# A change to a kernel

A Trainium2 kernel in raw Bass for eight cores. Each change is traced through the code before it is run; then its result is given, and at the end why.

## The inputs

From the reference program:

~~~python
D_MODEL = 1024
BATCH = 1
SEQ = 512
DEPTH = 2
CHUNK = 64
SC_WIDTH = D_MODEL // 2
SC_KERNEL = 3
GLA_HEADS = 4
GLA_DK = D_MODEL // 2 // GLA_HEADS
GLA_DV = D_MODEL // GLA_HEADS
GLA_RANK = 16
GLA_GATE_NORM = 16.0
CF_KERNEL = 31
MLP_HIDDEN = 4 * D_MODEL
EPS = 1e-6
GLA_KEY = GLA_HEADS * GLA_DK
GLA_VAL = GLA_HEADS * GLA_DV
AB_SPLIT = (SC_WIDTH, SC_WIDTH, SC_WIDTH, GLA_KEY, GLA_KEY, GLA_VAL, GLA_VAL, GLA_RANK)
AB_IN = sum(AB_SPLIT)
AB_MIX = SC_WIDTH + GLA_VAL
kernel_name = "hybrid_shortconv_gla_conformer_trunk"
_drawn_inputs = setup_inputs
def setup_inputs(seed: int = 0) -> dict:
    key = jax.random.key(seed)
    ks = iter(jax.random.split(key, 32))
    ne = (DEPTH + 1) // 2
    no = DEPTH // 2
    D = D_MODEL
    def nrm(shape, scale):
        return jax.random.normal(next(ks), shape, jnp.float32) * scale
    def gain(shape):
        return 1.0 + nrm(shape, 0.02)
    return {
        "x": nrm((BATCH, SEQ, D), 1.0),
        "norm_mix_pre": gain((DEPTH, D)),
        "norm_mix_post": gain((DEPTH, D)),
        "norm_mlp_pre": gain((DEPTH, D)),
        "norm_mlp_post": gain((DEPTH, D)),
        "ab_w_in": nrm((ne, D, AB_IN), D ** -0.5),
        "gla_w_gk2": nrm((ne, GLA_RANK, GLA_KEY), GLA_RANK ** -0.5),
        "gla_b_gk2": nrm((ne, GLA_KEY), 0.01),
        "sc_w_conv": nrm((ne, SC_KERNEL, SC_WIDTH), SC_KERNEL ** -0.5),
        "gla_norm_g": gain((ne, GLA_DV)),
        "ab_w_out": nrm((ne, AB_MIX, D), AB_MIX ** -0.5),
        "cf_w_pw1": nrm((no, D, 2 * D), D ** -0.5),
        "cf_b_pw1": nrm((no, 2 * D), 0.01),
        "cf_w_dw": nrm((no, CF_KERNEL, D), CF_KERNEL ** -0.5),
        "cf_b_dw": nrm((no, D), 0.01),
        "cf_ln_g": gain((no, D)),
        "cf_ln_b": nrm((no, D), 0.01),
        "cf_w_pw2": nrm((no, D, D), D ** -0.5),
        "cf_b_pw2": nrm((no, D), 0.01),
        "mlp_w1": nrm((DEPTH, D, MLP_HIDDEN), D ** -0.5),
        "mlp_w2": nrm((DEPTH, MLP_HIDDEN, D), MLP_HIDDEN ** -0.5),
    }
def setup_inputs(seed=0):
    import zlib
    import numpy as np
    out = dict(_drawn_inputs(seed))
    spreads = {}
    factors = {'norm_mix_post': 2.914,
     'norm_mlp_pre': 3.347,
     'norm_mlp_post': 10.866,
     'gla_b_gk2': 8.0,
     'gla_norm_g': 5.177,
     'cf_b_pw1': 8.0,
     'cf_b_dw': 5.486,
     'cf_ln_g': 24.762,
     'cf_ln_b': 49.831,
     'cf_b_pw2': 35.471}
    for name, (base, spread) in spreads.items():
        noise = np.random.default_rng([zlib.crc32(name.encode()), seed]).standard_normal(out[name].shape)
        drawn = base * np.exp(spread * noise) if base else spread * noise
        out[name] = __import__('jax').numpy.asarray(drawn.astype(out[name].dtype))
    for name, factor in factors.items():
        out[name] = (out[name] * factor).astype(out[name].dtype)
    return out
~~~

## The kernel

This version passes the check below. Parts that the changes do not touch are left out, as marked.

~~~python
from contextlib import ExitStack
import concourse.bass as bass
import numpy as np
from concourse import mybir
NCORES = 8
P = 128
D = 1024
SEQ = 512
KT = D // P
OWN = SEQ // NCORES
W = P
TILES = SEQ // P
WIN = TILES - 1
HEADS = 4
DK = D // 2 // HEADS
DV = D // HEADS
RANK = 16
QUAD = 32
RANK_ROWS = 2 * QUAD + RANK
KEY = HEADS * DK
SCW = D // 2
GATE_NORM = 16.0
CF_K = 31
HALO = CF_K - 1
CONV_IN = OWN + HALO
HID = 4 * D
HT = HID // P
EPS = 1e-6
LEVELS = 7
HALF = P // 2
CK = 4
CN = 512
CHUNK = CK * CN
STAGES = [("in_proj", 18), ("out_proj", 6), ("up0", 16), ("down0", 16), ("pw1", 8), ("pw2", 4), ("up1", 16), ("down1", 16)]
# ... lines 35 to 38 left out
CHUNKS = _at
RAW = 7
SPLIT = 4
AHEAD = SPLIT - 1
WHOLE_FROM, OWN_FROM = FIRST["pw1"], FIRST["pw2"]
LATE_CHUNKS = [20, 21, 27] + [WHOLE_FROM + RAW + 3 + n for n in range(SPLIT)] + [OWN_FROM + RAW + 3 + SPLIT + n for n in range(3)] + [OWN_FROM + 21, OWN_FROM + 22]
LATE_KB = [16, 24, 32] + [None] * SPLIT + [44, 52, 68, 0, 8]
LATE_SLOTS = {chunk: RAW + n for n, chunk in enumerate(LATE_CHUNKS)}
FROM_HI, FROM_TAPS, FROM_CONV = RAW + 3, RAW + 3 + SPLIT, RAW + 6 + SPLIT
def _slots():
    order, held, out = [(s, None) for s in range(RAW)], {}, []
    for i in range(CHUNKS):
        slot, before = (LATE_SLOTS[i], None) if i in LATE_SLOTS else order.pop(0)
        order.append((slot, i))
        held[slot] = held.get(slot, 0) + 1
        out.append((slot, held[slot], before))
    return out
SLOTS = _slots()
POOL_TAPS = 12
GROUPS = ["k", "q", "sc_x", "sc_c", "sc_b", "v0", "v1", "gate0", "gate1"]
GROUP_COL = {"sc_x": 0, "sc_b": SCW, "sc_c": 2 * SCW, "q": 3 * SCW, "k": 3 * SCW + KEY,
             "v0": 3 * SCW + 2 * KEY, "v1": 3 * SCW + 2 * KEY + CN,
             "gate0": 3 * SCW + 2 * KEY + D, "gate1": 3 * SCW + 2 * KEY + D + CN}
LR_COL = 3 * SCW + 2 * KEY + 2 * D
GROUP_BANK = {"q": 7, "sc_x": 1, "sc_c": 2, "sc_b": 3, "v0": 0, "v1": 1, "gate0": 0, "gate1": 1}
VEC_SIZES = [("mix_pre", 2 * KT), ("mix_post", 2 * KT), ("mlp_pre", 2 * KT), ("mlp_post", 2 * KT),
# ... lines 65 to 70 left out
NVEC = _at
def build(nc, stream, x_t, x_tok, w_lr_in, w_gk2, b_gk2, vecs, squares, masks, halo_valid, b_pw2_rows, out_t):
    fp32, f32r, u8 = mybir.dt.float32, mybir.dt.float32r, mybir.dt.uint8
    ALU, ACT = mybir.AluOpType, mybir.ActivationFunctionType
    ctx = ExitStack()
    with ctx:
        def sb(name, shape, dt=fp32):
            return ctx.enter_context(nc.sbuf_tensor(name, shape, dt))
        def sem(name):
            return ctx.enter_context(nc.semaphore(name))
        raw, w_lo = [], []
        for i in range(RAW):
            with nc.sbuf_tensor(f"w_lo{i}", [P, CHUNK], f32r) as low_part:
                w_lo.append(low_part)
            raw.append(sb(f"raw{i}", [P, CHUNK]))
        w_hi, raw_hi = [], []
        for i in range(SPLIT):
            with nc.sbuf_tensor(f"w_hi{i}", [P, CHUNK], f32r) as high_part:
# ... lines 89 to 100 left out
        r_idle = sb("r_idle", [P, 1])
        arena_kb = 106
        def place(name, kb, shape, dt=fp32):
            with ExitStack() as below:
                if kb:
                    below.enter_context(nc.sbuf_tensor(name + "_below", [P, kb * 256], fp32))
                return below.enter_context(nc.sbuf_tensor(name, shape, dt))
        xk = place("xk", 0, [P, TILES - 1, D])
        xk_win = place("xk_win", 76, [P, D])
        hx_lo = place("hx_lo", 12, [P, TILES, KT, P], f32r)
        hx_hi = place("hx_hi", 28, [P, TILES, KT, P], f32r)
        xt = place("xt", 44, [P, TILES, KT, P])
        g_tok = place("g_tok", 60, [P, TILES, KEY])
        softp = place("softp", 68, [P, TILES, KEY])
        kd = place("kd", 76, [P, TILES - 1, KEY])
# ... lines 116 to 128 left out
        k_lv = place("k_lv", 95, [P, HEADS, P])
        scores = place("scores", 97, [P, HEADS, P])
        b_gk = place("b_gk", 86, [P, KEY])
        w_lr = place("w_lr", 102, [P, KT, RANK_ROWS])
        wgk2_hl = place("wgk2_hl", 88, [RANK_ROWS, KEY], f32r)
        lr_hl = place("lr_hl", 90, [RANK_ROWS, SEQ], f32r)
        wgk2 = place("wgk2", 92, [RANK_ROWS, KEY])
        junk = place("junk", 68, [P, D])
        sc_x = place("sc_x", 99, [P, SCW])
        sc_p = place("sc_p", 101, [P, SCW])
        sc_b = place("sc_b", 103, [P, SCW])
# ... lines 140 to 176 left out
        ctx.enter_context(nc.sbuf_tensor("arena", [P, arena_kb * 256], fp32))
        ps = ctx.enter_context(nc.psum_tensor("ps", [P, 8, 512], fp32))
# ... lines 179 to 181 left out
        after = sq_const[:, 3 * P:4 * P]
        all_g = sq_const[:, 4 * P:5 * P]
        pair = sq_const[:, 5 * P:6 * P]
        fold = sq_const[:, 5 * P:5 * P + OWN]
        def vcol(name, c):
            return vec[:, VEC[name] + c:VEC[name] + c + 1]
        def vcols(name, c, n, m):
            return vec[:, VEC[name] + c:VEC[name] + c + n].rearrange("p (a i) -> p a i", i=1).broadcast_to([P, n, m])
        eps = vcol("eps", 0)
# ... lines 191 to 195 left out
        s_lr_in = sem("s_lr_in")
        s_gk_in = sem("s_gk_in")
        s_bgk_in = sem("s_bgk_in")
        s_xt = [sem(f"s_xt{i}") for i in range(4)]
        s_xk = [sem(f"s_xk{i}") for i in range(TILES)]
        s_raw = [sem(f"s_raw{i}") for i in range(len(raw))]
        s_out = sem("s_out")
        s_hi = sem("s_hi")
        s_lo = sem("s_lo")
        s_used = sem("s_used")
        s_hx_hi = sem("s_hx_hi")
# ... lines 207 to 216 left out
        s_zeroed = sem("s_zeroed")
        s_x_copied = sem("s_x_copied")
        s_w_lr_gained = sem("s_w_lr_gained")
        s_lr_ps = sem("s_lr_ps")
        s_lr_hi = sem("s_lr_hi")
        s_lr_lo = sem("s_lr_lo")
        s_gk_abs = sem("s_gk_abs")
        s_g_12 = sem("s_g_12")
        s_k_out = sem("s_k_out")
        s_gk_ps = sem("s_gk_ps")
# ... lines 227 to 308 left out
        UP = (FIRST["up0"], FIRST["up1"])
        DOWN = (FIRST["down0"], FIRST["down1"])
        OUT, PW1, PW2 = FIRST["out_proj"], FIRST["pw1"], FIRST["pw2"]
        ENDS = [dict(last=(OUT + 3, OUT + 5), bank=(2, 3), gain=("mix_post", 0), pre=("mlp_pre", 0), bias=None, n=W),
                dict(last=(DOWN[0] + 7, DOWN[0] + 15), bank=(0, 1), gain=("mlp_post", 0), pre=("mix_pre", KT), bias=None, n=W),
                dict(last=(PW2 + 1, PW2 + 3), bank=(2, 3), gain=("mix_post", KT), pre=("mlp_pre", KT), bias="b_pw2", n=OWN),
                dict(last=(DOWN[1] + 7, DOWN[1] + 15), bank=(0, 1), gain=("mlp_post", KT), pre=None, bias=None, n=OWN)]
        def mlp_group(i, lag):
            for layer in range(2):
                g, odd = divmod(i - lag - UP[layer] - 1, 2)
                if not odd and 0 <= g < 8:
                    return layer, g
            return None
        def x_tokens(n):
            return x[:, :, W - n:]
        def squares_of(n):
            return flat(sq[:, :, :])[:, 0:KT * n].rearrange("p (a n) -> p a n", n=n)
        def products_of(g, t0, t1):
            buf, first = prod[g % 2], 0
            if g == 3:
                on_pool = t0 >= CF_K - POOL_TAPS
                buf, first = prod_last[on_pool], on_pool * (CF_K - POOL_TAPS)
            return buf[:, :, (t0 - first) * OWN:(t1 - first) * OWN]
# ... lines 332 to 344 left out
        VE_TAPS = CF_K - POOL_TAPS
        def tap_ranges(g):
            return ((0, VE_TAPS),) if g < 2 else ((0, VE_TAPS // 2), (VE_TAPS // 2, VE_TAPS))
        def parts_done(g):
            return sum(2 * len(tap_ranges(before)) for before in range(g))
        def at_level(lv):
            s = P >> lv
            return s, s // 2, halves(flat(b_t[:, :, :]), s)
        @block.sync
        def _(sp):
            def load(i):
                slot, _, before = SLOTS[i]
                if before is not None:
                    sp.wait_ge(s_used, before + 1)
                elif slot >= FROM_CONV:
                    sp.wait_ge(s_used, OWN_FROM + 4)
                elif slot >= FROM_TAPS:
                    sp.wait_ge(s_tap_sums_ps, 2)
                    sp.wait_ge(s_tap_sums, 4)
                elif slot >= FROM_HI:
                    sp.wait_ge(s_used, WHOLE_FROM)
                elif slot >= RAW:
                    sp.wait_ge(s_used, GROUPS.index("gate0") * 2)
                    if slot == RAW + 2:
                        sp.wait_ge(s_mix_lo, 5)
                sp.dma_start(raw[slot][:, :], stream[i]).then_inc(s_raw[slot], 16)
                if i == PW1 - RAW:
                    sp.wait_ge(s_b_rows_zero, 1)
                    sp.dma_start(b_rows[0:OWN, :], b_pw2_rows).then_inc(s_b_rows, 16)
            sp.dma_start(vec[:, :], vecs).then_inc(s_vec, 16)
            sp.dma_start(w_lr[:, :, :], w_lr_in).then_inc(s_lr_in, 16)
            for j in range(4):
                sp.dma_start(xt[:, :, 2 * j:2 * j + 2, :], x_t[:, :, 2 * j:2 * j + 2, :]).then_inc(s_xt[j], 16)
                if j == 0:
                    load(0)
            load(1)
            sp.dma_start(wgk2[:, :], w_gk2).then_inc(s_gk_in, 16)
            for t in range(TILES):
                sp.dma_start(xk[:, t, :] if t < WIN else xk_win[:, :], x_tok[t]).then_inc(s_xk[t], 16)
            sp.dma_start(b_gk[:, :], b_gk2).then_inc(s_bgk_in, 16)
            sp.dma_start(sq_const[:, :], squares).then_inc(s_const, 16)
            sp.dma_start(mask_in[:, :], masks).then_inc(s_mask, 16)
            sp.dma_start(valid[:, :], halo_valid).then_inc(s_mask, 16)
            for i in range(2, CHUNKS):
                load(i)
            for half in range(2):
                sp.wait_ge(s_x_new, 3 * KT + 4 * half + 4)
                sp.dma_start(out_t[:, 4 * half:4 * half + 4, :], x[:, 4 * half:4 * half + 4, W - OWN:]).then_inc(s_out, 16)
            sp.wait_ge(s_out, 32)
        @block.gpsimd
        def _(pool):
            X_COPY = GROUPS.index("sc_b") * 2 + 2
            nc.gpsimd.memset(scores[:, :, :], 0.0).then_inc(s_zeroed, 1)
            nc.gpsimd.memset(k_lv[:, :, :], 0.0).then_inc(s_zeroed, 1)
            pool.wait_ge(s_gates, 2)
            nc.gpsimd.tensor_tensor(g_12[:, :], g_tok[:, 1, :], g_tok[:, 2, :], ALU.add).then_inc(s_g_12, 1)
            pool.wait_ge(s_used, X_COPY)
            for j in range(4):
                pool.wait_ge(s_xt[j], 16)
            nc.gpsimd.tensor_copy(x[:, :, :], xt[:, WIN, :, :]).then_inc(s_x_copied, 1)
            pool.wait_ge(s_mix_lo, 5)
            nc.gpsimd.memset(b_rows[:, :], 0.0).then_inc(s_b_rows_zero, 1)
            for g in range(4):
                pool.wait_ge(s_u_masked, g + 1)
                if g == 2:
                    pool.wait_ge(s_tap_sums, 2)
                for m in range(2):
                    tap_products(nc.gpsimd, g, m, CF_K - POOL_TAPS, CF_K).then_inc(s_prod_p, 1)
        @block.scalar
        def _(act):
            def split(i):
                if i >= WHOLE_FROM:
                    return
                slot, times, _ = SLOTS[i]
                act.wait_ge(s_raw[slot], 16 * times)
                if i >= SPLIT:
                    act.wait_ge(s_used, i - SPLIT + 1)
                nc.scalar.activation(w_hi[i % SPLIT][:, :], raw[SLOTS[i][0]][:, :], ACT.Copy).then_inc(s_hi, 1)
            act.wait_ge(s_vec, 16)
            for kt in range(KT):
                if kt == 2:
                    split(0)
                act.wait_ge(s_xt[kt // 2], 16)
                nc.scalar.activation(hx_hi[:, :, kt, :], xt[:, :, kt, :], ACT.Copy, scale=vcol("mix_pre", kt)).then_inc(s_hx_hi, 1)
            for i in range(1, AHEAD - 1):
                split(i)
            act.wait_ge(s_lr_ps, 1)
            nc.scalar.activation(lr_hl[:, :], ps[0:RANK_ROWS, 4, :], ACT.Copy).then_inc(s_lr_hi, 1)
            act.wait_ge(s_gk_in, 16)
            nc.scalar.activation(wgk2_hl[:, :], wgk2[:, :], ACT.Copy).then_inc(s_lr_hi, 1)
            for t in range(TILES):
                act.wait_ge(s_xk[t], 16)
                src = xk[:, t, :] if t < WIN else xk_win[:, :]
                if t:
                    act.wait_ge(s_x_squares, t)
                nc.scalar.activation(junk[:, :], src, ACT.Square, accum_out=r4[:, t:t + 1]).then_inc(s_x_squares, 1)
                if t < WIN:
                    act.wait_ge(s_hx_lo, KT)
                    nc.scalar.activation(xk_hi[:, t, :], src, ACT.Copy).then_inc(s_xk_hi, 1)
            act.wait_ge(s_x_squares, TILES)
            nc.scalar.activation(r4[:, :], r4[:, :], ACT.Sqrt, bias=eps, scale=1.0 / D).then_inc(s_x_root, 1)
            split(AHEAD - 1)
            def mixer(i):
                if i == 2:
                    act.wait_ge(s_used, 2)
                    act.wait_ge(s_x_rms, 1)
                    for t in range(1, TILES):
                        dst = kd[:, t, :] if t < WIN else k_tok[:, :]
                        nc.scalar.activation(dst, ps[:, t, :], ACT.Copy, scale=r4[:, t:t + 1]).then_inc(s_k_out, 1)
                if i == 4:
                    act.wait_ge(s_k_t_ps, 1)
                    nc.scalar.activation(flat(k_t[:, :, :]), ps[:, 4, :], ACT.Copy).then_inc(s_k_t, 1)
                    act.wait_ge(s_q_t_ps, 1)
                    nc.scalar.activation(flat(q_t[:, :, :]), ps[:, 5, :], ACT.Copy).then_inc(s_q_t, 1)
                if i == 6:
                    act.wait_ge(s_b_ps, 1)
                    nc.scalar.activation(flat(b_t[:, :, :]), ps[:, 4, :], ACT.Copy).then_inc(s_b_t, 1)
                    for t in range(TILES - 1):
                        act.wait_ge(s_decay_ps, t + 1)
# ... lines 464 to 510 left out
            def softplus(i):
                if i == 1:
                    act.wait_ge(s_gk_abs, TILES)
                    nc.scalar.activation(softp[:, :, :], softp[:, :, :], ACT.Exp, scale=-1.0).then_inc(s_softplus, 1)
                if i == 2:
                    act.wait_ge(s_softplus, 1)
                    for half in range(2):
                        at = slice(2 * half, 2 * half + 2)
                        nc.scalar.activation(softp[:, at, :], softp[:, at, :], ACT.Ln, bias=1.0).then_inc(s_softplus, 1)
# ... lines 520 to 560 left out
            def end_x(i):
                for n, e in enumerate(ENDS):
                    if i == e["last"][1] + 1 and e["pre"]:
                        for m in range(KT):
                            act.wait_ge(s_x_new, KT * n + m + 1)
                            dst = (hx_hi[:, WIN, m, :], h_whole[:, m, :], h_own[:, m, :])[n]
                            nc.scalar.activation(dst, x_tokens(e["n"])[:, m, :], ACT.Copy, scale=vcol(e["pre"][0], e["pre"][1] + m)).then_inc(s_h_hi, 1)
                        src = x_tokens(e["n"]).rearrange("p a (r n) -> p a r n", r=1).broadcast_to([P, KT, W // e["n"], e["n"]])
                        dst = squares_of(W).rearrange("p a (r n) -> p a r n", n=e["n"])
                        nc.scalar.activation(dst, src, ACT.Square).then_inc(s_h_squares, 1)
# ... lines 571 to 583 left out
            def conv_gates(i):
                for g in range(4):
                    if i == (PW1 + 2 * g + 3 if g < 3 else PW2):
                        act.wait_ge(s_pw1_turned, g + 1)
                        for m in range(2):
                            if g:
                                act.wait_ge(s_glu, 2 * (g - 1) + m + 1)
                            nc.scalar.activation(sg[:, m, :], ps[:, 4 + g % 2, (2 + m) * CONV_IN:(3 + m) * CONV_IN], ACT.Sigmoid,
                                                 bias=vcol("b_pw1", KT + 2 * g + m)).then_inc(s_glu_gate, 1)
# ... lines 593 to 618 left out
        def _(dve):
            def split(i):
                if i >= WHOLE_FROM:
                    return
                dve.wait_ge(s_hi, i + 1)
                nc.vector.tensor_tensor(w_lo[SLOTS[i][0]][:, :], raw[SLOTS[i][0]][:, :], w_hi[i % SPLIT][:, :].bitcast(fp32),
                                        ALU.subtract).then_inc(s_lo, 1)
            dve.wait_ge(s_vec, 16)
            dve.wait_ge(s_lr_in, 16)
            nc.vector.tensor_tensor(w_lr[:, :, :], w_lr[:, :, :], vcols("mix_pre", 0, KT, RANK_ROWS), ALU.mult).then_inc(s_w_lr_gained, 1)
            for kt in range(KT):
                if kt == 2:
                    split(0)
                dve.wait_ge(s_hx_hi, kt + 1)
                nc.vector.scalar_tensor_tensor(hx_lo[:, 1:, kt, :], xt[:, 0:WIN, kt, :], vcol("mix_pre", kt),
                                               hx_hi[:, 0:WIN, kt, :].bitcast(fp32), ALU.mult, ALU.subtract)
                nc.vector.scalar_tensor_tensor(hx_lo[:, 0, kt, :], xt[:, WIN, kt, :], vcol("mix_pre", kt),
                                               hx_hi[:, WIN, kt, :].bitcast(fp32), ALU.mult, ALU.subtract).then_inc(s_hx_lo, 1)
            for i in range(1, AHEAD - 1):
                split(i)
            dve.wait_ge(s_lr_hi, 2)
            at = slice(QUAD, QUAD + RANK)
            nc.vector.tensor_tensor(lr_hl[at, :], ps[at, 4, :], lr_hl[at, :].bitcast(fp32), ALU.subtract).then_inc(s_lr_lo, 1)
            at = slice(2 * QUAD, 2 * QUAD + RANK)
            nc.vector.tensor_tensor(wgk2_hl[at, :], wgk2[at, :], wgk2_hl[at, :].bitcast(fp32), ALU.subtract).then_inc(s_lr_lo, 1)
            for t in range(TILES - 1):
                dve.wait_ge(s_xk_hi, t + 1)
                nc.vector.tensor_tensor(xk_lo[:, t, :], xk[:, t, :], xk_hi[:, t, :].bitcast(fp32), ALU.subtract).then_inc(s_xk_lo, 1)
            rw = r4[:, WIN:WIN + 1]
            def mixer(i):
                if i == 1:
# ... lines 650 to 653 left out
                    for t in range(TILES):
                        dve.wait_ge(s_gk_ps, t + 1)
                        nc.vector.scalar_tensor_tensor(g_tok[:, t, :], ps[:, 4 + t, :], r4[:, t:t + 1], b_gk[:, :],
                                                       ALU.mult, ALU.add).then_inc(s_gk, 1)
                        dve.wait_ge(s_gk, t + 1)
                        nc.vector.scalar_tensor_tensor(softp[:, t, :], g_tok[:, t, :], -1.0, g_tok[:, t, :], ALU.mult, ALU.max).then_inc(s_gk_abs, 1)
                if i == 2:
                    dve.wait_ge(s_used, 2)
                    nc.vector.tensor_scalar(kd[:, 0, :], ps[:, 0, :], r4[:, 0:1], None, ALU.mult).then_inc(s_k_first_out, 1)
                if i == 3:
# ... lines 664 to 728 left out
                        nc.vector.scalar_tensor_tensor(g_lo[:, kt, :], ps[:, 5 + kt % 2, :], vcol("mix_pre", kt),
                                                       g_hi[:, kt, :].bitcast(fp32), ALU.mult, ALU.subtract).then_inc(s_g_lo, 1)
                if i == 10:
                    dve.wait_ge(s_used, 10)
                    nc.vector.tensor_scalar(sc_b[:, :], ps[:, 3, :], rw, None, ALU.mult).then_inc(s_ev["sc_b"], 1)
# ... lines 734 to 813 left out
                        def low(m):
                            gain = vcol(e["pre"][0], e["pre"][1] + m)
                            dve.wait_ge(s_h_hi, KT * n + m + 1)
                            nc.vector.scalar_tensor_tensor(hx_lo[:, 0, m, :], x_tokens(tok)[:, m, :], gain, hx_hi[:, WIN, m, :].bitcast(fp32),
                                                           ALU.mult, ALU.subtract).then_inc(s_h_lo, 1)
# ... lines 819 to 841 left out
            def z_out(i):
                at = mlp_group(i, 1)
                if at and at[0] == 1:
                    g = at[1]
                    dve.wait_ge(s_used, i)
                    dve.wait_ge(s_h_rms, 3)
                    nc.vector.tensor_scalar(z_tok[:, g % 2, :], ps[:, g % 4, :], r_tok[:, :], None, ALU.mult).then_inc(s_z_ready, 1)
# ... lines 849 to 919 left out
        def _(pe):
            WARM_START, WARM_END, WARM_NORM = 8, 8, 6
            def keep_warm(n, bank, of=ident):
                for _ in range(n):
                    nc.tensor.matmul(ps[:, bank, 0:P], of, of, start=True, stop=True)
            def wait_chunk(i):
                if i >= WHOLE_FROM:
                    slot, times, _ = SLOTS[i]
                    pe.wait_ge(s_raw[slot], 16 * times)
                    return
                pe.wait_ge(s_lo, i + 1)
            def cols(i, a, part, c=0, n=CN):
                return (w_hi[i % SPLIT], w_lo[SLOTS[i][0]])[part][:, a * CN + c:a * CN + c + n]
            def product(out, hi, lo, i, a, start, stop, c=0, n=CN):
                nc.tensor.matmul(out, hi, cols(i, a, 0, c, n), start=start, stop=False)
                nc.tensor.matmul(out, lo, cols(i, a, 0, c, n), start=False, stop=False)
                return nc.tensor.matmul(out, hi, cols(i, a, 1, c, n), start=False, stop=stop)
            def product_own(bank, of, i, a, kt, n):
                at = slice(OWN * (kt % 2), OWN * (kt % 2) + OWN)
                return nc.tensor.matmul(ps[at, bank, :], of, raw[SLOTS[i][0]][:, a * CN:(a + 1) * CN], start=kt < 2, stop=kt >= n - 2)
            h_hi = lambda kt: hx_hi[:, WIN, kt, :]
            h_lo = lambda kt: hx_lo[:, 0, kt, :]
            def mixer_before(i):
                if i == 0:
                    pe.wait_ge(s_vec, 16)
                    keep_warm(WARM_START, 7, of=vec[:, 0:P])
                    pe.wait_ge(s_w_lr_gained, 1)
                    for kt in range(KT):
                        pe.wait_ge(s_xt[kt // 2], 16)
                        last = nc.tensor.matmul(ps[0:RANK_ROWS, 4, :], w_lr[:, kt, :], xt[:, :, kt, :], start=kt == 0, stop=kt == KT - 1)
                    last.then_inc(s_lr_ps, 1)
                if i == 1:
                    pe.wait_ge(s_lr_lo, 2)
                    for t in range(TILES):
                        nc.tensor.matmul(ps[:, 4 + t, :], lr_hl[:, t * P:(t + 1) * P], wgk2_hl[:, :], start=True, stop=True).then_inc(s_gk_ps, 1)
                if i == 4:
                    pe.wait_ge(s_const, 16)
                    pe.wait_ge(s_k_out, WIN)
                    pe.wait_ge(s_gk, TILES)
                    for hd in range(HEADS):
# ... lines 960 to 1032 left out
            def in_proj(i):
# ... lines 1034 to 1040 left out
                for a in range(CK):
                    kt = CK * j + a
                    edge = dict(start=kt == 0, stop=kt == KT - 1)
                    if name == "k":
                        pe.wait_ge(s_hx_lo, kt + 1)
                        for t in range(TILES):
                            last = product(ps[:, t, :], hx_hi[:, t, kt, :], hx_lo[:, (t + 1) % TILES, kt, :], i, a, **edge)
                        continue
                    last = product(ps[:, GROUP_BANK[name], :], h_hi(kt), h_lo(kt), i, a, **edge)
                    if name in ("v0", "v1"):
                        pe.wait_ge(s_g_lo, KT)
                        if name == "v1" and kt == 0:
                            pe.wait_ge(s_ev["sc_c"], 1)
                            pe.wait_ge(s_ev["sc_b"], 1)
                        for h in range(2):
                            hd = 2 * (name == "v1") + h
# ... lines 1057 to 1060 left out
            def out_proj(i):
                half, k0 = ((0, 0), (1, 0), (0, 4), (0, 8), (1, 4), (1, 8))[i - OUT]
                if k0 == 0:
                    pe.wait_ge(s_mix_lo, 1)
                    pe.wait_ge(s_state, HEADS)
                else:
                    pe.wait_ge(s_mix_lo, 1 + 2 * (k0 // 4))
                for a in range(CK):
                    last = product(ps[:, 2 + half, :], mix_hi[:, k0 + a, :], mix_lo[:, k0 + a, :], i, a,
                                   start=k0 + a == 0, stop=k0 + a == 11)
                return last
# ... lines 1072 to 1085 left out
            def up(layer, i):
                g, j = divmod(i - UP[layer], 2)
                if j == 0 and g >= 4:
                    pe.wait_ge(s_z_ready, 8 * layer + g - 3)
                return from_h(i, g % 4, j, 2 * layer)
            def down(layer, i):
                half, c = divmod(i - DOWN[layer], 8)
                if c == 0:
                    pe.wait_ge(s_z_ready, 8 * layer + 5 + half)
                pe.wait_ge((s_mid_lo, s_mid_hi)[layer], 8 * layer + c + 1)
                for a in range(CK):
                    kt = CK * c + a
                    if layer == 0:
                        last = product(ps[:, half, :], mid_hi[:, kt, :], mid_lo[:, kt, :], i, a, kt == 0, kt == HT - 1)
                    else:
                        last = product_own(half, mid_own[:, kt, :], i, a, kt, HT)
                return last
            def pw1(i):
                g, j = divmod(i - PW1, 2)
                return from_h(i, (g + 2) % 4, j, 1)
            def pw2(i):
                half, j = divmod(i - PW2, 2)
                pe.wait_ge(s_silu, j + 1)
                pe.wait_ge(s_pw1_out, 4)
                for a in range(CK):
                    kt = CK * j + a
                    last = product_own(2 + half, act_d[:, kt, :], i, a, kt, KT)
                return last
# ... lines 1114 to 1139 left out
                    def sums(bank, of, c0, c1):
                        for c in range(c0, c1, 2):
                            last = nc.tensor.matmul(ps[:, bank, 0:2 * OWN], ones, flat(of[:, c:c + 2, :]), start=c == 0, stop=c == KT - 2)
                        return last
# ... lines 1144 to 1183 left out
            for i in range(CHUNKS + 2):
# ... lines 1185 to 1188 left out
                if i < CHUNKS:
                    wait_chunk(i)
                    stage = [s for s, _ in STAGES if FIRST[s] <= i][-1]
                    run[stage](i).then_inc(s_used, 1)
_INS = ["stream", "x_t", "x_tok", "w_lr_in", "w_gk2", "b_gk2", "vecs", "squares", "masks", "halo_valid", "b_pw2_rows"]
def _columns(a):
    return np.ascontiguousarray(a.reshape(-1, P).T)
def _shape_constants():
    j, i = np.arange(P)[:, None], np.arange(P)[None, :]
    squares = np.concatenate([np.ones((P, P)), np.eye(P), (j <= i) / GATE_NORM, (j > i) / GATE_NORM, np.ones((P, P)) / GATE_NORM,
                              np.tile(np.eye(OWN), (P // OWN, P // OWN))], axis=1).astype(np.float32)
    levels = []
    for lv in range(LEVELS):
        s = P >> lv
        n = np.arange(HALF)
        row = (n // (s // 2)) * s + s // 2 + n % (s // 2)
        levels.append((j // s == row // s) & (j % s < s // 2))
    return squares, np.concatenate([*levels, j == i], axis=1).astype(np.float32)
def _chunk(w, k0, c0, n=CN):
    return w[k0 * P:(k0 + CK) * P, c0:c0 + n].reshape(CK, P, n).transpose(1, 0, 2)
def _three(a, axis):
    gap = list(a.shape)
    gap[axis] = QUAD - RANK
    gap = np.zeros(gap, a.dtype)
    return np.concatenate([a, gap, a, gap, a], axis=axis)
def _weight_stream(a):
    chunks = []
    for g in GROUPS:
        chunks += [_chunk(a["ab_w_in"][0], CK * j, GROUP_COL[g]) for j in range(2)]
    chunks += [_chunk(a["ab_w_out"][0], k0, CN * half) for half, k0 in ((0, 0), (1, 0), (0, 4), (0, 8), (1, 4), (1, 8))]
    def mlp(layer):
        up = [_chunk(a["mlp_w1"][layer], CK * j, CN * g) for g in range(8) for j in range(2)]
        return up + [_chunk(a["mlp_w2"][layer], CK * c, CN * half) for half in range(2) for c in range(8)]
    chunks += mlp(0)
    for g in range(4):
        for j in range(2):
            w = a["cf_w_pw1"][0]
            chunks.append(np.concatenate([_chunk(w, CK * j, CN // 2 * g, CN // 2), _chunk(w, CK * j, D + CN // 2 * g, CN // 2)], axis=2))
    chunks += [_chunk(a["cf_w_pw2"][0], CK * j, CN * half) for half in range(2) for j in range(2)]
    chunks += mlp(1)
    return np.ascontiguousarray(np.stack(chunks).reshape(CHUNKS, P, CHUNK))
def kernel(**inputs):
# ... lines 1231 to 1236 left out
             a["cf_ln_g"], a["cf_ln_b"], a["gla_norm_g"], a["sc_w_conv"], dw]
    cols = [_columns(p) for p in parts] + [np.full((P, 1), EPS, np.float32)]
    shared = {"stream": _weight_stream(a),
              "w_lr_in": _three(a["ab_w_in"][0][:, LR_COL:], 1).reshape(KT, P, RANK_ROWS).transpose(1, 0, 2),
              "w_gk2": _three(a["gla_w_gk2"][0], 0), "b_gk2": np.repeat(a["gla_b_gk2"], P, axis=0),
              "vecs": np.concatenate(cols, axis=1), "squares": squares, "masks": masks, "b_pw2_rows": np.repeat(a["cf_b_pw2"], OWN, axis=0)}
    shared = {n: np.ascontiguousarray(t) for n, t in shared.items()}
    padded = np.concatenate([np.zeros((SEQ - OWN, D), np.float32), a["x"][0]])
    maps = []
    for c in range(NCORES):
        rows = padded[OWN * c:OWN * c + SEQ].reshape(TILES, P, D)
        halo = np.arange(OWN * c - HALO, OWN * c) >= 0
        own = {"x_tok": np.ascontiguousarray(rows),
               "x_t": np.ascontiguousarray(rows.reshape(TILES, P, KT, P).transpose(3, 0, 2, 1)),
               "halo_valid": np.ascontiguousarray(np.repeat(halo[None].astype(np.float32), P, axis=0))}
        maps.append({**shared, **own})
    nc = bacc.Bacc("TRN2", target_bir_lowering=False, num_devices=NCORES)
    args = [nc.dram_tensor(n, maps[0][n].shape, mybir.dt.from_np(maps[0][n].dtype), kind="ExternalInput").ap() for n in _INS]
    out_t = nc.dram_tensor("out_t", (P, KT, OWN), mybir.dt.float32, kind="ExternalOutput").ap()
# ... lines 1256 to 1260 left out
~~~

## The check

Each version is built for the chip and then run in the instruction-level simulator with its race detector on. The run must end, and the outputs must be finite and agree with the reference within bounds. A version can fail by a data race, a semaphore race, a deadlock, NaN or inf, wrong values, a read of memory that it has not written, or a refusal by the build. The simulator fills memory that was never written with NaN and refuses most reads of bytes that still belong to an earlier tile.

## Change 1, to the kernel above

~~~diff
--- before.py
+++ after.py
@@ -16,7 +16,6 @@
 DV = D // HEADS
 RANK = 16
 QUAD = 32
-RANK_ROWS = 2 * QUAD + RANK
 KEY = HEADS * DK
 SCW = D // 2
 GATE_NORM = 16.0
@@ -40,6 +39,7 @@
 RAW = 7
 SPLIT = 4
 AHEAD = SPLIT - 1
+PIECED = 2
 WHOLE_FROM, OWN_FROM = FIRST["pw1"], FIRST["pw2"]
 LATE_CHUNKS = [20, 21, 27] + [WHOLE_FROM + RAW + 3 + n for n in range(SPLIT)] + [OWN_FROM + RAW + 3 + SPLIT + n for n in range(3)] + [OWN_FROM + 21, OWN_FROM + 22]
 LATE_KB = [16, 24, 32] + [None] * SPLIT + [44, 52, 68, 0, 8]
@@ -109,7 +109,7 @@
         xk_win = place("xk_win", 76, [P, D])
         hx_lo = place("hx_lo", 12, [P, TILES, KT, P], f32r)
         hx_hi = place("hx_hi", 28, [P, TILES, KT, P], f32r)
-        xt = place("xt", 44, [P, TILES, KT, P])
+        xt = place("xt", 44, [P, KT, TILES, P])
         g_tok = place("g_tok", 60, [P, TILES, KEY])
         softp = place("softp", 68, [P, TILES, KEY])
         kd = place("kd", 76, [P, TILES - 1, KEY])
@@ -129,10 +129,12 @@
         k_lv = place("k_lv", 95, [P, HEADS, P])
         scores = place("scores", 97, [P, HEADS, P])
         b_gk = place("b_gk", 86, [P, KEY])
-        w_lr = place("w_lr", 102, [P, KT, RANK_ROWS])
-        wgk2_hl = place("wgk2_hl", 88, [RANK_ROWS, KEY], f32r)
-        lr_hl = place("lr_hl", 90, [RANK_ROWS, SEQ], f32r)
-        wgk2 = place("wgk2", 92, [RANK_ROWS, KEY])
+        w_lr = place("w_lr", 102, [P, KT, QUAD])
+        lr_lo = place("lr_lo", 82, [P, SEQ], f32r)
+        wgk2_lo = place("wgk2_lo", 84, [P, KEY], f32r)
+        wgk2_hi = place("wgk2_hi", 88, [P, KEY], f32r)
+        lr_hi = place("lr_hi", 90, [P, SEQ], f32r)
+        wgk2 = place("wgk2", 92, [P, KEY])
         junk = place("junk", 68, [P, D])
         sc_x = place("sc_x", 99, [P, SCW])
         sc_p = place("sc_p", 101, [P, SCW])
@@ -198,6 +200,7 @@
         s_bgk_in = sem("s_bgk_in")
         s_xt = [sem(f"s_xt{i}") for i in range(4)]
         s_xk = [sem(f"s_xk{i}") for i in range(TILES)]
+        s_raw_first = sem("s_raw_first")
         s_raw = [sem(f"s_raw{i}") for i in range(len(raw))]
         s_out = sem("s_out")
         s_hi = sem("s_hi")
@@ -219,6 +222,8 @@
         s_w_lr_gained = sem("s_w_lr_gained")
         s_lr_ps = sem("s_lr_ps")
         s_lr_hi = sem("s_lr_hi")
+        s_gk2_hi = sem("s_gk2_hi")
+        s_gk2_lo = sem("s_gk2_lo")
         s_lr_lo = sem("s_lr_lo")
         s_gk_abs = sem("s_gk_abs")
         s_g_12 = sem("s_g_12")
@@ -313,6 +318,8 @@
                 dict(last=(DOWN[0] + 7, DOWN[0] + 15), bank=(0, 1), gain=("mlp_post", 0), pre=("mix_pre", KT), bias=None, n=W),
                 dict(last=(PW2 + 1, PW2 + 3), bank=(2, 3), gain=("mix_post", KT), pre=("mlp_pre", KT), bias="b_pw2", n=OWN),
                 dict(last=(DOWN[1] + 7, DOWN[1] + 15), bank=(0, 1), gain=("mlp_post", KT), pre=None, bias=None, n=OWN)]
+        def pieces_to(i):
+            return CK * PIECED + i - PIECED + 1
         def mlp_group(i, lag):
             for layer in range(2):
                 g, odd = divmod(i - lag - UP[layer] - 1, 2)
@@ -372,20 +379,24 @@
                     sp.wait_ge(s_b_rows_zero, 1)
                     sp.dma_start(b_rows[0:OWN, :], b_pw2_rows).then_inc(s_b_rows, 16)
             sp.dma_start(vec[:, :], vecs).then_inc(s_vec, 16)
-            sp.dma_start(w_lr[:, :, :], w_lr_in).then_inc(s_lr_in, 16)
             for j in range(4):
-                sp.dma_start(xt[:, :, 2 * j:2 * j + 2, :], x_t[:, :, 2 * j:2 * j + 2, :]).then_inc(s_xt[j], 16)
-                if j == 0:
-                    load(0)
-            load(1)
+                sp.dma_start(xt[:, 2 * j:2 * j + 2, :, :], x_t[:, 2 * j:2 * j + 2, :, :]).then_inc(s_xt[j], 16)
+                if j < 2:
+                    at = slice(j * CHUNK // 2, (j + 1) * CHUNK // 2)
+                    sp.dma_start(raw[0][:, at], stream[0][:, at]).then_inc((s_raw_first, s_raw[0])[j], 16)
+                if j == 1:
+                    sp.dma_start(w_lr[:, :, :], w_lr_in).then_inc(s_lr_in, 16)
+                if j == 2:
+                    load(1)
             sp.dma_start(wgk2[:, :], w_gk2).then_inc(s_gk_in, 16)
             for t in range(TILES):
                 sp.dma_start(xk[:, t, :] if t < WIN else xk_win[:, :], x_tok[t]).then_inc(s_xk[t], 16)
             sp.dma_start(b_gk[:, :], b_gk2).then_inc(s_bgk_in, 16)
+            load(2)
             sp.dma_start(sq_const[:, :], squares).then_inc(s_const, 16)
             sp.dma_start(mask_in[:, :], masks).then_inc(s_mask, 16)
             sp.dma_start(valid[:, :], halo_valid).then_inc(s_mask, 16)
-            for i in range(2, CHUNKS):
+            for i in range(3, CHUNKS):
                 load(i)
             for half in range(2):
                 sp.wait_ge(s_x_new, 3 * KT + 4 * half + 4)
@@ -401,7 +412,7 @@
             pool.wait_ge(s_used, X_COPY)
             for j in range(4):
                 pool.wait_ge(s_xt[j], 16)
-            nc.gpsimd.tensor_copy(x[:, :, :], xt[:, WIN, :, :]).then_inc(s_x_copied, 1)
+            nc.gpsimd.tensor_copy(x[:, :, :], xt[:, :, WIN, :]).then_inc(s_x_copied, 1)
             pool.wait_ge(s_mix_lo, 5)
             nc.gpsimd.memset(b_rows[:, :], 0.0).then_inc(s_b_rows_zero, 1)
             for g in range(4):
@@ -420,18 +431,24 @@
                 if i >= SPLIT:
                     act.wait_ge(s_used, i - SPLIT + 1)
                 nc.scalar.activation(w_hi[i % SPLIT][:, :], raw[SLOTS[i][0]][:, :], ACT.Copy).then_inc(s_hi, 1)
+            def piece(i, a):
+                if i == 0 and a < 2:
+                    act.wait_ge(s_raw_first, 16)
+                else:
+                    act.wait_ge(s_raw[SLOTS[i][0]], 16)
+                at = slice(a * CN, (a + 1) * CN)
+                nc.scalar.activation(w_hi[i][:, at], raw[SLOTS[i][0]][:, at], ACT.Copy).then_inc(s_hi, 1)
+            act.wait_ge(s_zeroed, 1)
+            nc.scalar.activation(r_idle[:, :], scores[:, 0, 0:1], ACT.Sqrt)
             act.wait_ge(s_vec, 16)
             for kt in range(KT):
-                if kt == 2:
-                    split(0)
                 act.wait_ge(s_xt[kt // 2], 16)
-                nc.scalar.activation(hx_hi[:, :, kt, :], xt[:, :, kt, :], ACT.Copy, scale=vcol("mix_pre", kt)).then_inc(s_hx_hi, 1)
-            for i in range(1, AHEAD - 1):
-                split(i)
+                nc.scalar.activation(hx_hi[:, :, kt, :], xt[:, kt, :, :], ACT.Copy, scale=vcol("mix_pre", kt)).then_inc(s_hx_hi, 1)
+                piece(*divmod(kt, CK))
+            act.wait_ge(s_gk_in, 16)
+            nc.scalar.activation(wgk2_hi[:, :], wgk2[:, :], ACT.Copy).then_inc(s_gk2_hi, 1)
             act.wait_ge(s_lr_ps, 1)
-            nc.scalar.activation(lr_hl[:, :], ps[0:RANK_ROWS, 4, :], ACT.Copy).then_inc(s_lr_hi, 1)
-            act.wait_ge(s_gk_in, 16)
-            nc.scalar.activation(wgk2_hl[:, :], wgk2[:, :], ACT.Copy).then_inc(s_lr_hi, 1)
+            nc.scalar.activation(lr_hi[:, :], ps[:, 4, :], ACT.Copy).then_inc(s_lr_hi, 1)
             for t in range(TILES):
                 act.wait_ge(s_xk[t], 16)
                 src = xk[:, t, :] if t < WIN else xk_win[:, :]
@@ -620,27 +637,28 @@
             def split(i):
                 if i >= WHOLE_FROM:
                     return
-                dve.wait_ge(s_hi, i + 1)
+                dve.wait_ge(s_hi, pieces_to(i))
                 nc.vector.tensor_tensor(w_lo[SLOTS[i][0]][:, :], raw[SLOTS[i][0]][:, :], w_hi[i % SPLIT][:, :].bitcast(fp32),
                                         ALU.subtract).then_inc(s_lo, 1)
+            def piece(i, a):
+                dve.wait_ge(s_hi, CK * i + a + 1)
+                at = slice(a * CN, (a + 1) * CN)
+                nc.vector.tensor_tensor(w_lo[SLOTS[i][0]][:, at], raw[SLOTS[i][0]][:, at], w_hi[i][:, at].bitcast(fp32), ALU.subtract).then_inc(s_lo, 1)
             dve.wait_ge(s_vec, 16)
-            dve.wait_ge(s_lr_in, 16)
-            nc.vector.tensor_tensor(w_lr[:, :, :], w_lr[:, :, :], vcols("mix_pre", 0, KT, RANK_ROWS), ALU.mult).then_inc(s_w_lr_gained, 1)
             for kt in range(KT):
-                if kt == 2:
-                    split(0)
                 dve.wait_ge(s_hx_hi, kt + 1)
-                nc.vector.scalar_tensor_tensor(hx_lo[:, 1:, kt, :], xt[:, 0:WIN, kt, :], vcol("mix_pre", kt),
+                nc.vector.scalar_tensor_tensor(hx_lo[:, 1:, kt, :], xt[:, kt, 0:WIN, :], vcol("mix_pre", kt),
                                                hx_hi[:, 0:WIN, kt, :].bitcast(fp32), ALU.mult, ALU.subtract)
-                nc.vector.scalar_tensor_tensor(hx_lo[:, 0, kt, :], xt[:, WIN, kt, :], vcol("mix_pre", kt),
+                nc.vector.scalar_tensor_tensor(hx_lo[:, 0, kt, :], xt[:, kt, WIN, :], vcol("mix_pre", kt),
                                                hx_hi[:, WIN, kt, :].bitcast(fp32), ALU.mult, ALU.subtract).then_inc(s_hx_lo, 1)
-            for i in range(1, AHEAD - 1):
-                split(i)
-            dve.wait_ge(s_lr_hi, 2)
-            at = slice(QUAD, QUAD + RANK)
-            nc.vector.tensor_tensor(lr_hl[at, :], ps[at, 4, :], lr_hl[at, :].bitcast(fp32), ALU.subtract).then_inc(s_lr_lo, 1)
-            at = slice(2 * QUAD, 2 * QUAD + RANK)
-            nc.vector.tensor_tensor(wgk2_hl[at, :], wgk2[at, :], wgk2_hl[at, :].bitcast(fp32), ALU.subtract).then_inc(s_lr_lo, 1)
+                piece(*divmod(kt, CK))
+                if kt == 3:
+                    dve.wait_ge(s_lr_in, 16)
+                    nc.vector.tensor_tensor(w_lr[:, :, :], w_lr[:, :, :], vcols("mix_pre", 0, KT, QUAD), ALU.mult).then_inc(s_w_lr_gained, 1)
+            dve.wait_ge(s_gk2_hi, 1)
+            nc.vector.tensor_tensor(wgk2_lo[:, :], wgk2[:, :], wgk2_hi[:, :].bitcast(fp32), ALU.subtract).then_inc(s_gk2_lo, 1)
+            dve.wait_ge(s_lr_hi, 1)
+            nc.vector.tensor_tensor(lr_lo[:, :], ps[:, 4, :], lr_hi[:, :].bitcast(fp32), ALU.subtract).then_inc(s_lr_lo, 1)
             for t in range(TILES - 1):
                 dve.wait_ge(s_xk_hi, t + 1)
                 nc.vector.tensor_tensor(xk_lo[:, t, :], xk[:, t, :], xk_hi[:, t, :].bitcast(fp32), ALU.subtract).then_inc(s_xk_lo, 1)
@@ -927,7 +945,8 @@
                     slot, times, _ = SLOTS[i]
                     pe.wait_ge(s_raw[slot], 16 * times)
                     return
-                pe.wait_ge(s_lo, i + 1)
+                if i >= PIECED:
+                    pe.wait_ge(s_lo, pieces_to(i))
             def cols(i, a, part, c=0, n=CN):
                 return (w_hi[i % SPLIT], w_lo[SLOTS[i][0]])[part][:, a * CN + c:a * CN + c + n]
             def product(out, hi, lo, i, a, start, stop, c=0, n=CN):
@@ -943,15 +962,13 @@
                 if i == 0:
                     pe.wait_ge(s_vec, 16)
                     keep_warm(WARM_START, 7, of=vec[:, 0:P])
+                if i == 1:
                     pe.wait_ge(s_w_lr_gained, 1)
                     for kt in range(KT):
                         pe.wait_ge(s_xt[kt // 2], 16)
-                        last = nc.tensor.matmul(ps[0:RANK_ROWS, 4, :], w_lr[:, kt, :], xt[:, :, kt, :], start=kt == 0, stop=kt == KT - 1)
+                        quad = slice(kt % 4 * QUAD, kt % 4 * QUAD + QUAD)
+                        last = nc.tensor.matmul(ps[quad, 4, :], w_lr[:, kt, :], xt[:, kt, :, :], start=kt < 4, stop=kt >= 4)
                     last.then_inc(s_lr_ps, 1)
-                if i == 1:
-                    pe.wait_ge(s_lr_lo, 2)
-                    for t in range(TILES):
-                        nc.tensor.matmul(ps[:, 4 + t, :], lr_hl[:, t * P:(t + 1) * P], wgk2_hl[:, :], start=True, stop=True).then_inc(s_gk_ps, 1)
                 if i == 4:
                     pe.wait_ge(s_const, 16)
                     pe.wait_ge(s_k_out, WIN)
@@ -1041,8 +1058,17 @@
                 for a in range(CK):
                     kt = CK * j + a
                     edge = dict(start=kt == 0, stop=kt == KT - 1)
+                    if kt == 6 and name == "k":
+                        pe.wait_ge(s_lr_lo, 1)
+                        pe.wait_ge(s_gk2_lo, 1)
+                        for t in range(TILES):
+                            at = slice(t * P, (t + 1) * P)
+                            nc.tensor.matmul(ps[:, 4 + t, :], lr_hi[:, at], wgk2_hi[:, :], start=True, stop=False)
+                            nc.tensor.matmul(ps[:, 4 + t, :], lr_lo[:, at], wgk2_hi[:, :], start=False, stop=False)
+                            nc.tensor.matmul(ps[:, 4 + t, :], lr_hi[:, at], wgk2_lo[:, :], start=False, stop=True).then_inc(s_gk_ps, 1)
                     if name == "k":
                         pe.wait_ge(s_hx_lo, kt + 1)
+                        pe.wait_ge(s_lo, kt + 1)
                         for t in range(TILES):
                             last = product(ps[:, t, :], hx_hi[:, t, kt, :], hx_lo[:, (t + 1) % TILES, kt, :], i, a, **edge)
                         continue
@@ -1206,11 +1232,8 @@
     return squares, np.concatenate([*levels, j == i], axis=1).astype(np.float32)
 def _chunk(w, k0, c0, n=CN):
     return w[k0 * P:(k0 + CK) * P, c0:c0 + n].reshape(CK, P, n).transpose(1, 0, 2)
-def _three(a, axis):
-    gap = list(a.shape)
-    gap[axis] = QUAD - RANK
-    gap = np.zeros(gap, a.dtype)
-    return np.concatenate([a, gap, a, gap, a], axis=axis)
+def _quads(a):
+    return np.concatenate([a, np.zeros((QUAD - RANK, a.shape[1]), a.dtype)] * 4)
 def _weight_stream(a):
     chunks = []
     for g in GROUPS:
@@ -1237,8 +1260,8 @@
              a["cf_ln_g"], a["cf_ln_b"], a["gla_norm_g"], a["sc_w_conv"], dw]
     cols = [_columns(p) for p in parts] + [np.full((P, 1), EPS, np.float32)]
     shared = {"stream": _weight_stream(a),
-              "w_lr_in": _three(a["ab_w_in"][0][:, LR_COL:], 1).reshape(KT, P, RANK_ROWS).transpose(1, 0, 2),
-              "w_gk2": _three(a["gla_w_gk2"][0], 0), "b_gk2": np.repeat(a["gla_b_gk2"], P, axis=0),
+              "w_lr_in": np.pad(a["ab_w_in"][0][:, LR_COL:], ((0, 0), (0, QUAD - RANK))).reshape(KT, P, QUAD).transpose(1, 0, 2),
+              "w_gk2": _quads(a["gla_w_gk2"][0]), "b_gk2": np.repeat(a["gla_b_gk2"], P, axis=0),
               "vecs": np.concatenate(cols, axis=1), "squares": squares, "masks": masks, "b_pw2_rows": np.repeat(a["cf_b_pw2"], OWN, axis=0)}
     shared = {n: np.ascontiguousarray(t) for n, t in shared.items()}
     padded = np.concatenate([np.zeros((SEQ - OWN, D), np.float32), a["x"][0]])
@@ -1247,7 +1270,7 @@
         rows = padded[OWN * c:OWN * c + SEQ].reshape(TILES, P, D)
         halo = np.arange(OWN * c - HALO, OWN * c) >= 0
         own = {"x_tok": np.ascontiguousarray(rows),
-               "x_t": np.ascontiguousarray(rows.reshape(TILES, P, KT, P).transpose(3, 0, 2, 1)),
+               "x_t": np.ascontiguousarray(rows.reshape(TILES, P, KT, P).transpose(3, 2, 0, 1)),
                "halo_valid": np.ascontiguousarray(np.repeat(halo[None].astype(np.float32), P, axis=0))}
         maps.append({**shared, **own})
     nc = bacc.Bacc("TRN2", target_bir_lowering=False, num_devices=NCORES)
~~~

### Trace

**Step 1, the hunks.**
- `RANK_ROWS` goes and `PIECED = 2` comes.
- `xt` goes from `[P, TILES, KT, P]` to `[P, KT, TILES, P]`, still 16 KiB at 44.
- `w_lr` shrinks to `[P, KT, QUAD]` at 102. `lr_lo` (82), `wgk2_lo` (84), `wgk2_hi` (88) and `lr_hi` (90) replace the `_hl` pair, and `wgk2` spans 128 partitions.
- New semaphores: `s_raw_first`, `s_gk2_hi`, `s_gk2_lo`. `pieces_to` is new.
- SP: chunk 0 is loaded in two halves, `w_lr`, `load(1)` and `load(2)` move.
- Pool: the copy to `x` reads `xt[:, :, WIN, :]`.
- ACT: pieces for chunks 0 and 1, an early Sqrt into `r_idle`, the hi splits reordered.
- DVE: matching pieces, `w_lr` gain after kt 3, lo splits over 128 partitions.
- PE: low-rank matmul moves to i == 1, in four quadrants of bank 4; the gate matmuls move into chunk 1 at kt 6, banks 4 to 7.
- Host: `_quads`, padded `w_lr_in`, `x_t` transposed (3, 2, 0, 1).

**Step 2, piece counts.** ACT emits `piece(0,0)` to `piece(1,3)`, so `s_hi` reaches 8. `split(2)` makes it 9, and `pieces_to(2)` = 8 + 2 - 2 + 1 = 9. For i = 10 it is 17, and eight pieces plus chunks 2 to 10 are also 17. DVE's `s_lo` counts the same way. PE waits `s_lo >= kt + 1` for kt 0 to 7, which are exactly the pieces (0,0) to (1,3). The counts agree.

**Step 3, chunk 0 in halves.** Can ACT read a half that has not landed? Pieces a = 0, 1 cover columns 0 to 1023 and wait `s_raw_first`. Pieces 2, 3 wait `s_raw[0]` at 16, raised only by the second half. Each semaphore has one DMA in flight, and the full 16 means landed. Slot 0's later load counts to 32, as `times` = 2 requires. Closed by `(s_raw_first, s_raw[0])[j]`.

**Step 4, the in-place low part.** `w_lo` shares its bytes with `raw`. DVE's piece waits `s_hi >= CK*i + a + 1`, so ACT's read of that quarter has completed before it is overwritten.

**Step 5, early Sqrt.** It reads `scores[:, 0, 0:1]` after `s_zeroed >= 1`, and the first Pool instruction to raise that semaphore is the memset of `scores`. The bytes are written as 0.0.

**Step 6, quadrant matmul.** kt 0 to 3 open quadrants 0 to 3 with `start`, and kt 4 to 7 add to the same quadrants. Do four open groups in bank 4 clear each other? The Trainium skill's PSUM page says that `first_mm` clears the bank only over the quadrants written, and groups in different quadrants are independent. Each quadrant holds 16 rank rows and 16 zero rows, from the padding. Contracting 128 rows with `wgk2` repeated four times sums the partials. The values match the old product, and every row of `ps[:, 4, :]` is written before ACT reads it.

**Step 7, gate matmuls.** PE reaches kt 6 in chunk 1 after issuing the low-rank matmuls at i == 1. It waits `s_lr_lo`, raised by DVE after reading bank 4, which itself follows ACT's read through `s_lr_hi`. Thus the three engines take bank 4 in turn. ACT and DVE reach these splits once their eight pieces end; the pieces need only DMAs, Pool's first memset (through `s_zeroed`) and each other, and `s_w_lr_gained` comes at kt 3. No cycle appears. The terms are hi·hi, lo·hi and hi·lo, with one start and one stop per bank.

**Step 8, new places.** `lr_lo` is 82 to 84 and `wgk2_lo` 84 to 86. Printed neighbours are `kd` at 76 to 82 and `b_gk` at 86 to 88. `wgk2_hi`, `lr_hi`, `wgk2` keep 88 to 94. `w_lr` is 1 KiB at 102. No overlap is printed; lines 116 to 128 are left out.

**Step 9, the new `xt` layout against its neighbours in time.** Old tile t occupied 44 + 4t to 48 + 4t KiB, so WIN = 3 was 56 to 60. In the new layout each kt takes 2 KiB, and WIN's 512 bytes lie at the end of every one, spread over 44 to 60.

Pool reads WIN late: `pool.wait_ge(s_used, X_COPY)` with X_COPY = 4·2 + 2 = 10. Does anything reuse `xt` before that?

ACT writes `xk_hi[:, t, :]` for t = 0 to 2, 1024 wide, 4 bytes per element: 12 KiB. Its declaration is in omitted lines. Its guard is `act.wait_ge(s_hx_lo, KT)`. The `s_hx_lo` instructions read `xt` and `hx_hi` and write `hx_lo`; the latter two are still read by the k group, so bytes that this wait frees can only be `xt`'s.

**Step 10, test by space.** Could `xk_hi` lie elsewhere? In the arena, 0 to 12 holds `xk`, still being read; 12 to 44 holds `hx_lo` and `hx_hi`; 60 to 76 holds `g_tok` and `softp`, and 76 to 82 becomes `kd`. Above 82, `b_gk` and the gate operands take 86 to 94, and `k_lv` and `scores` are zeroed at 95 to 99, so no free run of 12 KiB remains.

Outside it, seven raw buffers of 8 KiB, four `w_hi` of 8 KiB and the 106 KiB arena make 194 of about 208 KiB. The constants, masks, `x` and others share the 14 left. Only 44 to 60 has room, and the old code, which needed WIN at 56 to 60, allows just 44 to 56 there.

**Step 11, follow it.** In the new layout 44 to 56 is kt 0 to 5, all four tiles, WIN included. ACT overwrites it with copies of `xk` after `s_hx_lo` reaches 8. Pool's copy comes after ten chunks; PE at i == 4 waits `s_k_out`, which ACT raises later in its queue than the `xk_hi` copies. So the overwrite precedes the copy on every schedule, and no race arises. `x` then receives token-major rows for kt 0 to 5 in place of transposed window values, finite but wrong. `x` is the residual stream, stored at the end through `out_t`.

**Step 12, remaining.** The DVE and ACT reads `xt[:, kt, ...]`, the DMA slices and host transpose agree on the new order. `load(2)` uses slot 2, with no waits.

**Step 13, forecast.** The counts, banks and gate operands hold. The fault is Pool's late read of `xt[:, :, WIN, :]`, whose bytes for six of eight kt belong by then to `xk_hi`. The placement is inferred from the guard and the space, its line being left out. The likely outcome is a finite output that disagrees with the reference.

Verdict before the run: it gives wrong values (chance of passing: 14 in 100).

### Result

The version read memory that it had not written, or went out of bounds.

~~~text
RuntimeError: Attempt to read data for sbuf tensor xt (id: 47) accessed memory that's potentially conflicting with
  - xk_hi (line 107, 
~~~

## Trying a fix

Steps 9 to 11 found this fault. The message, cut after `xk_hi (line 107,`, names `xt` (id 47) as read and `xk_hi` as the conflicting tensor. The `xt` layout is the line at fault: `WIN` has to return to 56 to 60 KiB.

~~~diff
--- before.py
+++ after.py
@@ -110,5 +110,5 @@
         hx_lo = place("hx_lo", 12, [P, TILES, KT, P], f32r)
         hx_hi = place("hx_hi", 28, [P, TILES, KT, P], f32r)
-        xt = place("xt", 44, [P, KT, TILES, P])
+        xt = place("xt", 44, [P, TILES, KT, P])
         g_tok = place("g_tok", 60, [P, TILES, KEY])
         softp = place("softp", 68, [P, TILES, KEY])
@@ -381,5 +381,5 @@
             sp.dma_start(vec[:, :], vecs).then_inc(s_vec, 16)
             for j in range(4):
-                sp.dma_start(xt[:, 2 * j:2 * j + 2, :, :], x_t[:, 2 * j:2 * j + 2, :, :]).then_inc(s_xt[j], 16)
+                sp.dma_start(xt[:, :, 2 * j:2 * j + 2, :], x_t[:, :, 2 * j:2 * j + 2, :]).then_inc(s_xt[j], 16)
                 if j < 2:
                     at = slice(j * CHUNK // 2, (j + 1) * CHUNK // 2)
@@ -413,5 +413,5 @@
             for j in range(4):
                 pool.wait_ge(s_xt[j], 16)
-            nc.gpsimd.tensor_copy(x[:, :, :], xt[:, :, WIN, :]).then_inc(s_x_copied, 1)
+            nc.gpsimd.tensor_copy(x[:, :, :], xt[:, WIN, :, :]).then_inc(s_x_copied, 1)
             pool.wait_ge(s_mix_lo, 5)
             nc.gpsimd.memset(b_rows[:, :], 0.0).then_inc(s_b_rows_zero, 1)
@@ -444,5 +444,5 @@
             for kt in range(KT):
                 act.wait_ge(s_xt[kt // 2], 16)
-                nc.scalar.activation(hx_hi[:, :, kt, :], xt[:, kt, :, :], ACT.Copy, scale=vcol("mix_pre", kt)).then_inc(s_hx_hi, 1)
+                nc.scalar.activation(hx_hi[:, :, kt, :], xt[:, :, kt, :], ACT.Copy, scale=vcol("mix_pre", kt)).then_inc(s_hx_hi, 1)
                 piece(*divmod(kt, CK))
             act.wait_ge(s_gk_in, 16)
@@ -648,7 +648,7 @@
             for kt in range(KT):
                 dve.wait_ge(s_hx_hi, kt + 1)
-                nc.vector.scalar_tensor_tensor(hx_lo[:, 1:, kt, :], xt[:, kt, 0:WIN, :], vcol("mix_pre", kt),
+                nc.vector.scalar_tensor_tensor(hx_lo[:, 1:, kt, :], xt[:, 0:WIN, kt, :], vcol("mix_pre", kt),
                                                hx_hi[:, 0:WIN, kt, :].bitcast(fp32), ALU.mult, ALU.subtract)
-                nc.vector.scalar_tensor_tensor(hx_lo[:, 0, kt, :], xt[:, kt, WIN, :], vcol("mix_pre", kt),
+                nc.vector.scalar_tensor_tensor(hx_lo[:, 0, kt, :], xt[:, WIN, kt, :], vcol("mix_pre", kt),
                                                hx_hi[:, WIN, kt, :].bitcast(fp32), ALU.mult, ALU.subtract).then_inc(s_hx_lo, 1)
                 piece(*divmod(kt, CK))
@@ -968,5 +968,5 @@
                         pe.wait_ge(s_xt[kt // 2], 16)
                         quad = slice(kt % 4 * QUAD, kt % 4 * QUAD + QUAD)
-                        last = nc.tensor.matmul(ps[quad, 4, :], w_lr[:, kt, :], xt[:, kt, :, :], start=kt < 4, stop=kt >= 4)
+                        last = nc.tensor.matmul(ps[quad, 4, :], w_lr[:, kt, :], xt[:, :, kt, :], start=kt < 4, stop=kt >= 4)
                     last.then_inc(s_lr_ps, 1)
                 if i == 4:
@@ -1271,5 +1271,5 @@
         halo = np.arange(OWN * c - HALO, OWN * c) >= 0
         own = {"x_tok": np.ascontiguousarray(rows),
-               "x_t": np.ascontiguousarray(rows.reshape(TILES, P, KT, P).transpose(3, 2, 0, 1)),
+               "x_t": np.ascontiguousarray(rows.reshape(TILES, P, KT, P).transpose(3, 0, 2, 1)),
                "halo_valid": np.ascontiguousarray(np.repeat(halo[None].astype(np.float32), P, axis=0))}
         maps.append({**shared, **own})
~~~

`xt[:, WIN, :, :]` again fills 56 to 60 KiB, above the 12 KiB that `xk_hi` likely takes from 44, so Pool's late copy reads untouched bytes. ACT reaches its `xk_hi` writes only after `s_lr_ps` and `s_hx_lo`, so the moved matmul has finished with tiles 0 to 2. No count or size changes. The remaining risk is a second fault, such as `lr_lo` or `wgk2_lo` meeting a left-out placement at 82 to 86. Chance of passing: 82 in 100.

The patched version passed the check.

The run confirms that `xt[:, WIN, :, :]` at 56 to 60 KiB is safe from `xk_hi`; no chip ran it. The patch cures the fault but gives up the kt-major `xt` and `x_t`; the other parts stay. "`WIN` has to return" is too strong: Pool's copy done before the `xk_hi` writes would also keep its bytes. A wait in ACT alone would deadlock, because the copy waits for `s_used` at 10 and PE gets there only after ACT has passed those writes. The copy would have to move earlier, and the printed lines do not show whether `x` may be written then. The declaration of `xk_hi` is left out, so its address is inferred. No further printed place needs mending.

## Why change 1 failed

The deciding rule is the check's: it refuses most reads of a tensor's bytes that another tensor has since taken. Here waits order the writes before the read, and the read was refused all the same. Before the change only the place of `WIN` protected the late copy: tile 3 began at 56 KiB, where the 12 KiB inferred for `xk_hi` end. No wait held `xk_hi` back for Pool. On a chip, by the code's order, `x` would get `xk_hi` data (not run).

The trace in hindsight. Steps 9 to 11 reached the fault; the miss is the class. Step 11 ended "`x` then receives token-major rows ... finite but wrong", and step 13 forecast a finite output that disagrees with the reference. Both assumed that the run would go on to the comparison. The check refuses Pool's copy itself, before any output exists.

Step 10 infers the place from the printed tensors alone. The message confirms that `xk_hi` and `xt` share bytes, and the patched version, with `WIN` back at 56 to 60 KiB, passed, which agrees with 44 to 56. Its total is right: 56 + 32 + 106 = 194 KiB.

Step 8 closed its places on static overlap alone; for `xt`, the time of the last read decides. Its sentence "No overlap is printed" is also false: `w_lr` at 102 to 103 lies inside `sc_p`, printed at 101 to 103. That overlap did no harm, since the patched version keeps both places and passed. The count in step 2 holds on recount: `pieces_to(10)` is 17.

To carry over. When a layout change moves the slice that is read last inside a buffer whose space is reused, recompute that slice's bytes and compare its last read with the first write of each tensor placed there. Where the checker tracks which tensor owns bytes, forecast a refused read and not wrong values for most reads of bytes that another tensor has taken.
